# A change to a kernel

A Trainium2 kernel in raw Bass. Each change is traced through the code before it is run; then its result is given, and at the end why.

## The inputs

From the reference program:

~~~python
D_MODEL = 1024
BATCH = 1
SEQ = 256
DEPTH = 4
N_MIXERS = 3
N_A = (DEPTH + 2) // 3
N_B = (DEPTH + 1) // 3
N_C = DEPTH // 3
ATTN_GROUPS = ((128, 1), (512, 4), (2048, 16))
N_GROUPS = len(ATTN_GROUPS)
HEADS_PER_GROUP = 16
HEAD_DIM = 64
ROT_DIM = HEAD_DIM // 4
ROPE_THETA = 500000.0
QKV_WIDTH = 3 * N_GROUPS * HEADS_PER_GROUP * HEAD_DIM
ATTN_OUT_WIDTH = HEADS_PER_GROUP * HEAD_DIM
SC_WIDTH = 3
CONF_CONV_WIDTH = 31
FFN_DIM = 2816
FFN_CONV_WIDTH = 3
EPS_RMS = 1e-6
EPS_LN = 1e-5
NEG_INF = -1e30
DEPTH_2 = 1
N_META = 16
A_HEADS = 4
A_DK = 64
A_DV = 2 * A_DK
B_HEADS = 4
B_DQ = 128
B_DC = 256
B_DV = 128
IDX_HEADS = 8
IDX_DIM = 64
IDX_TOPK_MAX = 256
REL_BUCKETS = 32
REL_MAX_DIST = 128
N_BIAS_HEADS = A_HEADS + B_HEADS
D_FF = 2816
Q_BLOCK = 128
EPS = 1e-6
A_SCALE = A_DK ** -0.5
B_SCALE = B_DC ** -0.5
N_IN = sum(IN_SIZES)
IN_SPLITS = [int(v) for v in np.cumsum(IN_SIZES)[:-1]]
D_MIX = A_HEADS * A_DV + B_HEADS * B_DV
_drawn_inputs = setup_inputs
def setup_inputs(seed=0):
    out = dict(first_inputs(seed))
    for name, value in second_inputs(seed + 1).items():
        if name != "x":
            out[name + "_2"] = value
    return out
def setup_inputs(seed=0):
    import zlib
    import numpy as np
    out = dict(_drawn_inputs(seed))
    spreads = {}
    factors = {'cc_b_pw1': 7.819,
     'cc_b_dw': 3.794,
     'cc_ln_b': 7.971,
     'cc_b_pw2': 4.695,
     'rel_bias_2': 5.611,
     'ffn1_norm_2': 8.0,
     'mix_norm_2': 7.46,
     'a_q_norm_2': 8.0,
     'a_k_norm_2': 8.0,
     'a_lambda_q2_2': 26.448,
     'a_lambda_k2_2': 22.84,
     'a_subln_2': 200.0,
     'b_kv_norm_2': 8.0,
     'b_q_norm_2': 8.0,
     'ffn2_norm_2': 23.109,
     'a_lambda_q1_2': 8.0,
     'a_lambda_k1_2': 8.0}
    for name, (base, spread) in spreads.items():
        noise = np.random.default_rng([zlib.crc32(name.encode()), seed]).standard_normal(out[name].shape)
        drawn = base * np.exp(spread * noise) if base else spread * noise
        out[name] = __import__('jax').numpy.asarray(drawn.astype(out[name].dtype))
    for name, factor in factors.items():
        out[name] = (out[name] * factor).astype(out[name].dtype)
    return out
~~~

## The kernel

This version passes the check below. Parts that the changes do not touch are left out, as marked.

~~~python
import math
from contextlib import ExitStack
import numpy as np
import concourse.bass as bass
from concourse import mybir
F32 = mybir.dt.float32
F32R = mybir.dt.float32r
BF16 = mybir.dt.bfloat16
I32 = mybir.dt.int32
ALU = mybir.AluOpType
ACT = mybir.ActivationFunctionType
AX = mybir.AxisListType.X
P = 128
SEQ = 256
META = 16
TW = SEQ + META
QT = SEQ // P
D = 1024
KD = D // P
FF = 2816
KF = FF // P
# ... lines 22 to 32 left out
N_BIAS = 8
BUCKETS = 32
SKEW = 400
# ... lines 36 to 46 left out
C_IDENT, C_BLK, C_FREQ, C_SIGN, C_HOT, C_CAUSAL = 0, 128, 256, 257, 258, 258 + SKEW
C_MASK = C_CAUSAL + TW
C_END = C_MASK + 1152
def constants():
# ... lines 51 to 58 left out
    half = BUCKETS // 2
    for i in range(SKEW - 1):
        n = TW - 1 - i
        if n < 0:
            b = BUCKETS
        elif n < half:
            b = n
        else:
            large = np.float32(np.log(np.float32(n) / np.float32(half))) / np.float32(math.log(128 / half))
            b = min(half + int(np.float32(large * np.float32(half))), BUCKETS - 1)
        c[b, C_HOT + i] = 1.0
# ... lines 70 to 79 left out
TABLES = {"ffn_in": ACT.Silu, "swiglu": ACT.Silu, "cc_in": ACT.Sigmoid, "qk": ACT.Exp}
class Phase:
    def __init__(self, kind, n, kts, src, c0=META, w=SEQ, gain=0, bias=None, scale=1.0, layer=0, no=0):
        self.kind, self.n, self.kts, self.src = kind, n, kts, src
        self.spb = len(kts)
        self.c0, self.w = c0, w
        self.gain, self.bias, self.scale, self.layer, self.no = gain, bias, scale, layer, no
        self.s0, self.base, self.before, self.prev, self.nxt = 0, {}, None, None, None
def param_rows():
    return [
        ("mix_norm_pre", DEPTH * KD), ("mix_norm_post", DEPTH * KD), ("ffn_norm_pre", DEPTH * KD),
        ("ffn_norm_post", DEPTH * KD), ("ffn_w_conv", DEPTH * 3 * 2 * KF), ("sc_w_conv", 3 * KD),
# ... lines 92 to 105 left out
def build(nc, A, out, upto=99):
# ... lines 107 to 114 left out
    phases = []
# ... lines 116 to 125 left out
    for l in range(DEPTH):
        kind = l % 3
        gain = dict(gain=col["mix_norm_post"] + l * KD)
        phases.append(Phase("prenorm", 0, [], None, gain=col["mix_norm_pre"] + l * KD, c0=META, w=SEQ))
        if kind == 0:
            wq, wo = A["attn_w_qkv"][l // 3], A["attn_w_o"][l // 3]
            phases.append(Phase("qk", 12, K8, cols(wq, (0, SW), (512, 512))))
            phases.append(Phase("v", 6, K8, cols(wq, (6144, 6144 + SW), (512, 512)), no=attn_no))
            phases.append(Phase("attention", 0, [], None, no=attn_no))
            attn_no += 1
            phases.append(Phase("out", 2, K8, cols(wo, (0, SW), (512, 512)), bias=None, **gain))
        elif kind == 1:
            wi, wo = A["sc_w_in"][0], A["sc_w_out"][0]
            phases.append(Phase("sc_ch", 4, K8, cols(wi, (D, 2 * D), (SW, SW))))
            phases.append(Phase("sc_b", 2, K8, cols(wi, (0, SW), (512, 512))))
            phases.append(Phase("out", 2, K8, cols(wo, (0, SW), (512, 512)), bias=None, **gain))
        else:
            wi, wo = A["cc_w_pw1"][0], A["cc_w_pw2"][0]
            phases.append(Phase("cc_in", 4, K8, cols(wi, (D, 0), (SW, SW))))
            phases.append(Phase("cc_mid", 0, [], None))
            phases.append(Phase("out", 2, K8, cols(wo, (0, SW), (512, 512)), bias=col["cc_b_pw2"], **gain))
        phases.append(Phase("postnorm", 0, [], None, gain=None))
        phases.append(Phase("prenorm", 0, [], None, gain=col["ffn_norm_pre"] + l * KD, c0=META, w=SEQ))
        phases.append(Phase("ffn_in", 11, K8, cols(A["ffn_w_in"][l], (0, FF), (SW, SW)), layer=l))
        phases.append(Phase("out", 2, K22, ffn_out(A["ffn_w_out"][l]), bias=None,
                            gain=col["ffn_norm_post"] + l * KD))
        phases.append(Phase("postnorm", 0, [], None))
    marks = [i for i, ph in enumerate(phases) if ph.kind == "postnorm"]
    def swiglu(tag, c0, w):
        phases.append(Phase("prenorm", 0, [], None, gain=col[tag + "_norm_2"], c0=c0, w=w))
        g, u = kmajor(A[tag + "_w_gate_2"][0]), kmajor(A[tag + "_w_up_2"][0])
        phases.append(Phase("swiglu", 11, K8, lambda i, j: (g, u)[j][:, :, bass.ds(i * SW, SW)], c0=c0, w=w))
        phases.append(Phase("add", 2, K22, ffn_out(A[tag + "_w_down_2"][0]), c0=c0, w=w, scale=0.5))
    swiglu("ffn1", 0, TW)
    phases.append(Phase("prenorm", 0, [], None, gain=col["mix_norm_2"], c0=0, w=TW))
    win = kmajor(A["w_in_2"][0])
    z_cols = [0, 512, 1536, 2304]
    phases.append(Phase("z", 4, K8, lambda i, j: win[:, :, z_cols[i] + j * SW:z_cols[i] + (j + 1) * SW]))
    phases.append(Phase("ckv", 1, K8, lambda i, j: win[:, :, 2048:2304] if j == 0 else win[:, :, 2816:2888]))
    phases.append(Phase("va", 1, K8, lambda i, j: win[:, :, 1024 + j * SW:1024 + (j + 1) * SW]))
    phases.append(Phase("mix2", 0, [], None))
    phases.append(Phase("add", 2, K8, cols(A["w_out_2"][0], (0, SW), (512, 512)), c0=META, w=SEQ, scale=1.0))
    swiglu("ffn2", META, SEQ)
    if upto < 8:
        phases = phases[:marks[upto] + 1]
    elif upto < 11:
        adds = [i for i, ph in enumerate(phases) if ph.kind == "add"]
        phases = phases[:adds[upto - 8] + 1]
    s = 0
    count = dict(t=KD, da=2, db=2, mid=0, pre=0, post=0, hid=0, hh=0, h=KD, fm=2, fs=2, tap=0, ssq=2)
    previous = None
    streams = []
    for ph in phases:
        ph.s0 = s
        ph.base = dict(count)
# ... lines 181 to 186 left out
        if ph.kind == "prenorm":
            count["pre"] += 1
        if ph.kind == "postnorm":
            count["post"] += 1
            count["h"] += KD
        ph.follows = None
        ph.before = previous
        if ph.kind in ("add", "postnorm"):
# ... lines 195 to 197 left out
        if ph.kind in ("ffn_in", "swiglu"):
            count["hid"] += KF
            count["hh"] += KF
        if ph.kind == "ffn_in":
            count["fm"] += KF
            count["fs"] += KF
            count["tap"] += 2 * KF
        if ph.kind in ("attention", "sc_b", "cc_mid"):
            count["hid"] += KD
        if ph.kind in ("sc_b", "cc_mid"):
            count["hh"] += KD
        if ph.kind == "mix2":
            count["hid"] += 4
        if ph.kind == "out":
            count["ssq"] += KD
    for ph, after in zip(phases, phases[1:]):
        ph.follows, after.prior = after.kind, ph
    for prev, ph in zip(streams, streams[1:]):
        prev.nxt, ph.prev = ph, prev
    final = Phase("end", 0, [], None)
    final.base, final.before = count, previous
    n_par_loads = par_loads()
    with ExitStack() as ctx:
        def sb(name, shape, dt=F32):
            return ctx.enter_context(nc.sbuf_tensor(name, shape, dt))
        def sem(name):
            return ctx.enter_context(nc.semaphore(name))
# ... lines 225 to 228 left out
        base = nc.sbuf_base
        where = [base]
# ... lines 231 to 234 left out
        TILE = TW * 4
        R_A = region(2 * KD * TILE)
        R_M = region(2 * KD * TILE)
        R_H = region(2 * KF * TILE)
        R_Q = region(48 * SEQ * 4)
        fence = sb("fence", [P, (where[0] - base) // 4])
        def put(name, shape, offset, dt=F32):
            return nc.alloc_sbuf_tensor_at(name, shape, dt, offset=offset)
        a_hi = put("a_hi", [P, KD, TW], R_A, F32R)
        a_lo = put("a_lo", [P, KD, TW], R_A + KD * TILE, F32R)
        m_out = put("m_out", [P, KD, TW], R_M)
        work = put("work", [P, KD, TW], R_M + KD * TILE)
        hid_hi = put("hid_hi", [P, KF, TW], R_H, F32R)
        hid_lo = put("hid_lo", [P, KF, TW], R_H + KF * TILE, F32R)
        qk = put("qk", [P, 48, SEQ], R_Q)
        v_tok = [put(f"v_tok{t}", [P, 3072], R_H + t * KF * TILE + KD * TILE) for t in range(2)]
        roped = [put(f"roped{j}", [P, 6, SEQ], R_H + j * KF * TILE) for j in range(2)]
        prob = [put("prob0", [P, 384], R_A + 12 * SEQ * 4),
                put("prob1", [P, 768], R_A + 12 * SEQ * 4 + 384 * 4)]
        o_tok = put("o_tok", [P, 2, D], R_M)
        probT = [put(f"probT{j}", [P, 384], R_M + 2 * D * 4 + j * 384 * 4) for j in range(3)]
        rope_c = put("rope_c", [P, 3, SEQ], R_M + 2 * D * 4 + 3 * 384 * 4)
        rope_s = sb("rope_s", [P, 3, SEQ])
        cv = put("cv", [P, 4, SEQ], R_Q)
        sg = put("sg", [P, 2, TW], R_Q + 4 * SEQ * 4)
        hs = put("hs", [P, 2, TW], R_Q + 4 * SEQ * 4 + 2 * TILE)
        ch = put("ch", [P, 4, SEQ], R_Q + 4 * SEQ * 4 + 4 * TILE)
        y_sc = put("y_sc", [P, KD, SEQ], R_Q + 4 * SEQ * 4 + 4 * TILE + 4 * SEQ * 4)
        gpad = put("gpad", [P, KD, PAD + SEQ], R_Q + 8192)
        cacc = put("cacc", [P, KD, SEQ], R_Q + 8192 + KD * (PAD + SEQ) * 4)
        diag = put("diag", [P, len(CC_PE) * TAPS, P], R_H)
# ... lines 266 to 276 stand in the diff
        qlat = put("qlat", [P, 8, SEQ], o2)
        c_tok = put("c_tok", [P, 3, 256], o2 + 8 * SEQ * 4)
        va = put("va", [P, 3, 512], o2 + 8 * SEQ * 4 + 3072)
        uk = put("uk", [P, 4, 256], o2 + 8 * SEQ * 4 + 3072 + 6144)
        uv = put("uv", [P, 8, P], o2 + 8 * SEQ * 4 + 3072 + 6144 + 4096)
        tmp1 = put("tmp1", [P, 14, TW], R_H + KD * TILE)
        tmp2 = put("tmp2", [P, 14, TW], R_H + KF * TILE + KD * TILE)
        y_out = put("y_out", [P, 2, D], R_Q)
# ... lines 285 to 287 left out
        ones = sb("ones", [P, P])
# ... lines 289 to 306 left out
        relb = small[0:BUCKETS + 1, 32:40]
        iwq = sb("iwq", [P, 16])
        mark = sb("mark", [P, 27])
        warm = sb("warm", [P, 64])
        st2 = sb("st2", [P, 16])
        top8 = sb("top8", [P, 8])
        ps = ctx.enter_context(nc.psum_tensor("ps", [P, 8, 512], F32))
        raw_landed = [sem(f"raw_landed{j}") for j in range(2)]
# ... lines 315 to 320 stand in the diff
        start_set, chain, lam_exp, cc_silu = sem("start_set"), sem("chain"), sem("lam_exp"), sem("cc_silu")
        relw_ready, rel_done, skew_ready, skew_stored, bias_landed = (
            sem("relw_ready"), sem("rel_done"), sem("skew_ready"), sem("skew_stored"), sem("bias_landed"))
        trig_ready, lprod_ready, lam_done, lam_ready, mask_ready = (
            sem("trig_ready"), sem("lprod_ready"), sem("lam_done"), sem("lam_ready"), sem("mask_ready"))
        arg_ready = sem("arg_ready")
        sq_ready, sum_done, std_ready, rstd_ready, an_ready, ahi_ready, a_ready = (
            sem("sq_ready"), sem("sum_done"), sem("std_ready"), sem("rstd_ready"), sem("an_ready"),
            sem("ahi_ready"), sem("a_ready"))
        h_ready, mh_ready = sem("h_ready"), sem("mh_ready")
        ssq_ready, post_sum, post_std, post_rstd = (
            sem("ssq_ready"), sem("post_sum"), sem("post_std"), sem("post_rstd"))
        tap_ready, silu_ready, hid_mul, hid_hi_ready, hid_ready = (
            sem("tap_ready"), sem("silu_ready"), sem("hid_mul"), sem("hid_hi_ready"), sem("hid_ready"))
        rope_in, rope_mid, rope_t1, rope_ready = sem("rope_in"), sem("rope_mid"), sem("rope_t1"), sem("rope_ready")
        sc_done = [sem(f"scores_done{q}") for q in range(2)]
        mx_ready = [sem(f"max_ready{q}") for q in range(2)]
        ex_ready = [sem(f"exp_ready{q}") for q in range(2)]
        rv_ready = [sem(f"rinv_ready{q}") for q in range(2)]
        pt_done = [sem(f"turned{j}") for j in range(3)]
        pt_copied = [sem(f"turned_copied{j}") for j in range(3)]
        o_done = [sem(f"o_done{q}") for q in range(2)]
        o_drained = [sem(f"o_drained{q}") for q in range(2)]
        oT_done, oT_hi = sem("oT_done"), sem("oT_hi")
        out_done, out_copied, out_stored = sem("out_done"), sem("out_copied"), sem("out_stored")
        cc_sum, cc_stat, cc_mu, cc_norm = sem("cc_sum"), sem("cc_stat"), sem("cc_mu"), sem("cc_norm")
        cc_tap_pool, diag_ready, cc_product, cc_drained = (
            sem("cc_tap_pool"), sem("diag_ready"), sem("cc_product"), sem("cc_drained"))
        u_landed, tap_mid, sc_tap, cc_tap, tables_ready = (
            sem("u_landed"), sem("tap_mid"), sem("sc_tap"), sem("cc_tap"), sem("tables_ready"))
        oa_clamped, oa_sq, oa_sum, oa_var, oa_root, oa_out = (
            sem("oa_clamped"), sem("oa_sq"), sem("oa_sum"), sem("oa_var"), sem("oa_root"), sem("oa_out"))
        oa_hi, ob_hi, ob_lo = sem("oa_hi"), sem("ob_hi"), sem("ob_lo")
        iw_done, iw_ready = sem("iw_done"), sem("iw_ready")
        ql_done, ql_copied, qn_ready = sem("ql_done"), sem("ql_copied"), sem("qn_ready")
        gn_sq, gn_sum, gn_std, gn_rstd, gn_out = (
            sem("gn_sq"), sem("gn_sum"), sem("gn_std"), sem("gn_rstd"), sem("gn_out"))
        ct_done, ct_copied = sem("ct_done"), sem("ct_copied")
        ix_done, ix_relu, ix_used, sel_ready = sem("ix_done"), sem("ix_relu"), sem("ix_used"), sem("sel_ready")
        s2_done, s2_biased, s2_max, s2_exp, s2_prob = (
            sem("s2_done"), sem("s2_biased"), sem("s2_max"), sem("s2_exp"), sem("s2_prob"))
        t2_done, t2_copied, ol_done, ol_copied, o2_done, o2_copied = (
            sem("t2_done"), sem("t2_copied"), sem("ol_done"), sem("ol_copied"), sem("o2_done"), sem("o2_copied"))
        scratch = nc.dram_tensor("skew_scratch", (P, N_BIAS, SKEW), F32, kind="Internal").ap()
# ... lines 365 to 369 left out
        def slot_free(eng, ph, i, j):
# ... lines 371 to 373 left out
            if j == 1:
                eng.wait_ge(tile_done, i * 4 + ph.base["t"])
            elif j == 0 and first:
                if ph.prev.spb == 2:
                    eng.wait_ge(tile_done, ph.base["t"] - 2)
                else:
                    eng.wait_ge(mid_used, ph.base["mid"])
            elif j == 0 and ph.spb == 2:
                eng.wait_ge(tile_done, i * 4 + (ph.base["t"] - 2))
            elif j == 0:
                eng.wait_ge(mid_used, i * 4 + ph.base["mid"])
            elif j == 4:
                eng.wait_ge(tile_done, i * 4 + (ph.base["t"] + 2))
            else:
                eng.wait_ge(mid_used, i * 4 + (ph.base["mid"] + {2: 1, 3: 2, 5: 3}[j]))
        def h_wait(eng, ph, k):
            b = ph.before
            if b is None:
                eng.wait_ge(h_ready, ph.base["h"] - KD + k + 1)
            elif k % 4 < 2:
                eng.wait_ge(drained_a, b.base["da"] + 2 * (k // 4) + k % 2 + 1)
            else:
                eng.wait_ge(drained_b, b.base["db"] + 2 * (k // 4) + k % 2 + 1)
# ... lines 397 to 418 left out
        norms += [([z[:, 16, :], z[:, 17, :]], ones, 1.0 / 256, [par[:, gc:gc + 1], par[:, gc + 1:gc + 2]])]
        norms += [([qlat[:, 2 * t, :], qlat[:, 2 * t + 1, :]], ones, 1.0 / 256,
                   [par[:, gl:gl + 1], par[:, gl + 1:gl + 2]]) for t in range(4)]
        tiles_before = [sum(len(x[0]) for x in norms[:n]) for n in range(len(norms) + 1)]
        def gn_squares(act, n):
            for k, src in enumerate(norms[n][0]):
# ... lines 425 to 435 left out
        def gn_sums(pe, n):
# ... lines 437 to 440 left out
            for k, src in enumerate(srcs):
# ... lines 442 to 445 left out
        def gn_scale(dve, n):
            srcs, _, _, gains = norms[n]
            w = srcs[0].shape[-1]
            dve.wait_ge(gn_std, n + 1)
            dve.wait_ge(gn_out, tiles_before[n])
            dve.reciprocal(rstd[:, 0:w], std[:, 0:w]).then_inc(gn_rstd, 1)
            dve.wait_ge(gn_rstd, n + 1)
# ... lines 453 to 458 stand in the diff
            act.activation(warm[:, loaded[0]:loaded[0] + 1], ident[:, 0:1], func)
        def combo(c):
            return (c % 8) // 4, c % 4
        def scores_count(c):
            return 2 * (c + 1) if c < 8 else 16 + (c - 7)
        def mix2_scalar(act, B):
            act.wait_ge(drained_b, B["db"])
            act.wait_ge(drained_a, B["da"])
            for n in range(8):
                act.wait_ge(ql_done, n + 1)
                act.copy(qlat[:, n, :], ps[:, n % 4, 0:SEQ]).then_inc(ql_copied, 1)
# ... lines 470 to 477 left out
            for k, (k0, kn) in enumerate(KT):
                act.wait_ge(ct_done, k + 1)
                act.copy(c_tok[0:kn, k, :], ps[0:kn, k, 0:256]).then_inc(ct_copied, 1)
# ... lines 481 to 495 left out
            def high_b(c):
                q, head = combo(c)
                act.wait_ge(o2_done, c + 1)
                act.copy(hid_hi[:, 4 + head, q * P:(q + 1) * P], ps[:, 5, 0:P]).then_inc(ob_hi, 1)
            exps(0)
            exps(1)
            for c in range(16):
# ... lines 503 to 508 left out
                act.copy(p2T[0:META, 0, :], ps[0:META, 6, 0:P])
                act.copy(p2T[:, 1:2 + q, :], ps[:, 6, P:(2 + q) * P].rearrange("p (k t) -> p k t", t=P)
# ... lines 511 to 515 left out
                if c < 8:
                    act.wait_ge(o2_done, c + 1)
                    act.copy(o_a[:, head, q * P:(q + 1) * P], ps[:, 5, 0:P]).then_inc(o2_copied, 1)
                else:
                    act.wait_ge(ol_done, c - 7)
                    act.wait_ge(o2_done, c)
                    act.copy(olT, ps[:, 7, 0:2 * P].rearrange("p (c t) -> p c t", c=2)).then_inc(ol_copied, 1)
# ... lines 523 to 530 left out
            for t in range(4):
                act.wait_ge(oa_out, t + 1)
                act.copy(hid_hi[:, t, 0:SEQ], o_a[:, t, :]).then_inc(oa_hi, 1)
# ... lines 534 to 633 left out
        def mix2_tensor(pe, B):
# ... lines 635 to 646 left out
            for k, (k0, kn) in enumerate(KT):
# ... lines 648 to 676 left out
            def turn(c):
# ... lines 678 to 680 left out
                for k, (k0, kn) in enumerate(KT[:2 + q]):
                    mm = pe.transpose(ps[0:kn, 6, k * P:(k + 1) * P], p2[c % 2][:, k0:k0 + kn], ident[:])
                mm.then_inc(t2_done, 1)
            def values(c):
# ... lines 685 to 687 left out
                if c < 8:
                    pe.wait_ge(o2_copied, c)
                    for k, (_, kn) in enumerate(kts):
# ... lines 691 to 695 left out
                for f in range(2):
                    for k, (_, kn) in enumerate(kts):
# ... lines 698 to 710 left out
            for c in range(16):
# ... lines 712 to 717 left out
                if 8 <= c < 12:
                    pe.wait_ge(oa_sq, c - 7)
                    pe.wait_ge(oa_var, c - 8)
                    pe.matmul(ps[:, 4, 0:SEQ], ones[:], work[:, c - 8, 0:SEQ], start=True, stop=True
                              ).then_inc(oa_sum, 1)
            project(15)
        def load_params(eng, share, landed):
            row, n = 0, 0
            for name, rows in param_rows():
                src = A[name]
# ... lines 728 to 747 left out
        def _(sp):
            xv = A["x"][0].rearrange("(t p) d -> p t d", p=P)
            sp.dma_start(ident[:], A["const"][:, C_IDENT:C_IDENT + P]).then_inc(ident_landed, 16)
            sp.dma_start(x_stage[:], xv).then_inc(x_landed, 16)
            sp.dma_start(m_stage[:], A["meta_tokens_2"]).then_inc(x_landed, 16)
            cst = A["const"]
# ... lines 754 to 760 stand in the diff
            load_params(sp, 0, par_landed)
            sp.wait_ge(start_set, 1)
            sp.dma_start(relb[0:BUCKETS, :], A["rel_bias_2"]).then_inc(rel_landed, 16)
            for ph in phases:
                if not ph.n:
                    continue
                if ph.kind == "ckv":
                    sp.wait_ge(skew_stored, 16)
                    sp.wait_ge(tile_done, ph.prior.base["t"])
                    skew = bass.AP(scratch.tensor, P - 1, [[N_BIAS * SKEW - 1, P], [SKEW, N_BIAS], [1, TW]])
                    sp.dma_start(m_out[:], skew).then_inc(bias_landed, 16)
# ... lines 772 to 777 stand in the diff
                        sp.wait_ge(lo_ready, i * ph.spb + (ph.s0 + j - 1))
                    sp.dma_start(slab_view(raw, ph, j), src).then_inc(raw_landed[j % 2], 16)
                if ph.kind in ("z", "cc_in"):
                    for i in range(ph.n):
                        for j in range(ph.spb):
                            load(i, j)
# ... lines 784 to 789 left out
                if ph.n > lo + 1:
                    with sp.Fori(lo, ph.n) as i:
# ... lines 792 to 794 left out
                    for j in range(ph.spb):
                        load(lo, j)
            sp.wait_ge(out_copied, 4)
            sp.dma_start(out[0].rearrange("(t p) d -> p t d", p=P), y_out[:]).then_inc(out_stored, 16)
            sp.wait_ge(out_stored, 16)
        @block.scalar
# ... lines 801 to 807 stand in the diff
                act.wait_ge(par_turned, j + 1)
                w = min(512, n_par - 512 * j)
                act.copy(par[:, 512 * j:512 * j + w], ps[:, 4 + j, 0:w]).then_inc(par_ready, 1)
            act.wait_ge(arg_ready, 2)
            act.activation(trig[4][:], trig[2][:], ACT.Sin).then_inc(trig_ready, 1)
            act.activation(trig[5][:], trig[3][:], ACT.Sin).then_inc(trig_ready, 1)
            act.wait_ge(lam_done, 1)
            act.activation(lexp, ps[:, 5, 0:2], ACT.Exp).then_inc(lam_exp, 1)
            def split_hi(ph, i, j):
                act.wait_ge(raw_landed[j % 2], (i * (ph.spb // 2) + (ph.s0 // 2 + j // 2 + 1)) * 16)
                slot_free(act, ph, i, j)
                act.copy(slab_view(w_hi, ph, j), slab_view(raw, ph, j)).then_inc(hi_ready, 1)
            def split_ahead(ph, i, is_last):
                if not is_last:
                    split_hi(ph, i + 1, 0)
                elif ph.nxt is not None:
                    split_hi(ph.nxt, 0, 0)
            split_hi(streams[0], 0, 0)
            for ph in phases:
                B = ph.base
                if ph.kind == "prenorm":
# ... lines 829 to 831 left out
                        act.activation(work[:, k, 0:w], h[:, k, c0:c0 + w], ACT.Square).then_inc(sq_ready, 1)
                    act.wait_ge(sum_done, n + 1)
                    act.activation(std[:, 0:w], ps[:, 4, 0:w], ACT.Sqrt, bias=eps_rms, scale=1.0 / D
                                   ).then_inc(std_ready, 1)
                    if ph.follows in TABLES:
                        load_table(act, TABLES[ph.follows])
# ... lines 838 to 854 stand in the diff
                        for j in range(4):
                            if j == 2:
                                split_ahead(ph, i, is_last)
                            act.wait_ge(tile_done, i * 4 + (B["t"] + j + 1))
                            if ph.kind == "qk":
                                o = qk[:, bass.ds(i * 4 + j, 1), :].rearrange("p a t -> p (a t)")
# ... lines 861 to 867 left out
                            act.copy(o, src).then_inc(drained_a if j < 2 else drained_b, 1)
                    bodies(act, ph.n, body)
                elif ph.kind == "attention":
                    a0 = HEADS * ph.no + 1
# ... lines 872 to 887 left out
                    def copy_turned(j, n):
                        act.wait_ge(pt_done[j], n + (a0 + 1))
                        act.wait_ge(o_done[min(j, 1)], n + a0)
                        act.copy(probT[j][:], ps[:, 3 + j, 0:384]).then_inc(pt_copied[j], 1)
# ... lines 892 to 908 left out
                    for k in range(KD):
                        act.wait_ge(oT_done, KD * ph.no + k + 1)
                        act.copy(hid_hi[:, k, 0:SEQ], ps[:, 4 + k % 4, 0:SEQ]).then_inc(oT_hi, 1)
                elif ph.kind == "out":
                    load_table(act, ACT.Sqrt)
                    def drain(i, j):
# ... lines 915 to 919 left out
                        if ph.bias is None:
# ... lines 921 to 955 left out
                elif ph.kind == "ffn_in":
                    taps = col["ffn_w_conv"] + ph.layer * 3 * 2 * KF
                    def first_tap(i, j):
# ... lines 959 to 963 left out
                        g = par[:, bass.ds(i * 2 + (taps + 2 * 2 * KF + (j % 2) + (j // 2) * KF), 1)]
# ... lines 965 to 997 left out
                elif ph.kind == "sc_b":
                    def body(i, is_last):
                        split_hi(ph, i, 1)
                        for j in range(4):
# ... lines 1002 to 1005 left out
                            act.copy(hid_hi[:, i * 4 + j, 0:SEQ], work[:, i * 4 + j, 0:SEQ]).then_inc(hid_hi_ready, 1)
                    for i in range(ph.n):
                        body(i, i == ph.n - 1)
                elif ph.kind == "cc_mid":
                    for t, k in enumerate(CC_PE):
# ... lines 1011 to 1015 left out
                    for t, k in enumerate(CC_PE):
# ... lines 1017 to 1020 left out
                    act.activation(std[:, 0:SEQ], ps[:, 4, 0:SEQ], ACT.Copy, scale=1.0 / D).then_inc(cc_mu, 1)
# ... lines 1022 to 1025 left out
                    act.activation(std[:, 0:SEQ], ps[:, 5, 0:SEQ], ACT.Sqrt, bias=eps_ln, scale=1.0 / D
                                   ).then_inc(cc_mu, 1)
                    load_table(act, ACT.Silu)
                    for k in range(KD):
# ... lines 1030 to 1034 left out
                        act.copy(hid_hi[:, k, 0:SEQ], work[:, k, 0:SEQ]).then_inc(hid_hi_ready, 1)
                elif ph.kind == "ckv":
# ... lines 1037 to 1040 left out
                    for j in range(2):
                        act.wait_ge(tile_done, B["t"] + j + 1)
                        act.copy(z[:, 16 + j, :], ps[:, j, 0:TW]).then_inc(drained_a, 1)
# ... lines 1044 to 1048 left out
                    act.copy(z[0:HD, 18, :], ps[0:HD, 2, 0:TW])
                    act.copy(z[HD:P, 18, :], ps[0:HD, 2, 0:TW]).then_inc(drained_b, 1)
# ... lines 1051 to 1056 left out
                elif ph.kind == "va":
                    split_hi(ph, 0, 1)
                    for j in range(4):
# ... lines 1060 to 1063 left out
                        if j % 2 == 0:
                            act.copy(va[:, 1, c:c + SW], ps[:, j, 0:SW]).then_inc(drained_a if j < 2 else drained_b, 1)
                        else:
                            act.copy(va[:, 2, c:c + SW], ps[:, j, 0:SW])
                            act.copy(va[0:META, 0, c:c + SW], ps[0:META, j, SW:2 * SW]
# ... lines 1069 to 1074 left out
            for t in range(4):
                act.wait_ge(out_done, t + 1)
                act.copy(y_out[:, t // 2, (t % 2) * 512:(t % 2 + 1) * 512], ps[:, 4 + t, :]).then_inc(out_copied, 1)
        @block.vector
        def _(dve):
# ... lines 1080 to 1084 left out
            dve.memset(relb, NEG).then_inc(start_set, 1)
# ... lines 1086 to 1088 left out
            dve.memset(ones[:], 1.0).then_inc(start_set, 1)
            for k, s in enumerate(sc_done + mx_ready + ex_ready + rv_ready + pt_done + pt_copied + o_done
                                  + o_drained + [rope_in, rope_mid, rope_t1, rope_ready]):
                dve.memset(mark[:, 4 + k:5 + k], 0.0).then_inc(s, 1)
            dve.memset(mark[:, 0:1], 0.0).then_inc(drained_a, 2)
            dve.memset(mark[:, 1:2], 0.0).then_inc(drained_b, 2)
            dve.memset(mark[:, 2:3], 0.0).then_inc(ssq_ready, 2)
            dve.memset(mark[:, 3:4], 0.0).then_inc(hid_mul, 2)
            dve.memset(mark[:, 26:27], 0.0).then_inc(silu_ready, 2)
            for k in range(KD):
# ... lines 1099 to 1105 stand in the diff
            link(dve.tensor_scalar(trig[0][:], trig[1][:], 1.0 / TWO_PI, ROUND, ALU.mult, ALU.add))
            link(dve.tensor_scalar(trig[0][:], trig[0][:], ROUND, None, ALU.subtract))
            for part in (PI_A, PI_B, PI_C):
                link(dve.scalar_tensor_tensor(out=trig[1][:], in0=trig[0][:], scalar=-part, in1=trig[1][:],
                                              op0=ALU.mult, op1=ALU.add))
            edge = 3.1415925
            link(dve.tensor_scalar(trig[3][:], trig[1][:], math.pi / 2, None, ALU.add))
            link(dve.tensor_scalar(trig[0][:], trig[3][:], math.pi, -TWO_PI, ALU.is_gt, ALU.mult))
            link(dve.tensor_tensor(trig[3][:], trig[3][:], trig[0][:], ALU.add))
            dve.tensor_scalar(trig[2][:], trig[1][:], edge, -edge, ALU.min, ALU.max).then_inc(arg_ready, 1)
# ... lines 1116 to 1125 stand in the diff
            dve.tensor_copy(trc[:, 1, :], trig[5][:])
            dve.tensor_scalar(trc[:, 0, :], trig[5][:], 0.125, None, ALU.mult).then_inc(tables_ready, 1)
            dve.wait_ge(par_ready, 2)
            g0, b0 = col["mix_norm_post"] + 2 * KD, col["cc_b_pw2"]
            dve.tensor_tensor(bgain, par[:, g0:g0 + KD], par[:, b0:b0 + KD], ALU.mult)
            dve.tensor_scalar(sub08, par[:, col["a_subln_2"]:col["a_subln_2"] + 1], (1.0 - LAM_INIT) * OA_SCALE, None, ALU.mult)
# ... lines 1132 to 1139 left out
            def split_ahead(ph, i, is_last):
                if not is_last:
                    split_lo(ph, i + 1, 0)
                elif ph.nxt is not None:
                    split_lo(ph.nxt, 0, 0)
            def rope(no, p, part):
                n = p * 2 + part
                r0 = HEADS * no + 1
                src = qk[:].rearrange("p (a g e) t -> p a g e t", a=2, g=3)[:, part, :, bass.ds(p, 1), :
# ... lines 1149 to 1157 left out
            for ph in phases:
                B = ph.base
                if ph.kind == "prenorm":
# ... lines 1161 to 1168 left out
                elif ph.kind == "postnorm":
# ... lines 1170 to 1175 left out
                elif ph.kind == "v":
                    def body(i, is_last):
                        if is_last:
                            dve.wait_ge(drained_a, B["da"])
                            dve.wait_ge(drained_b, B["db"])
                            rope(ph.no, 0, 0)
                        split_lo(ph, i, 1)
                        if is_last:
                            rope(ph.no, 0, 1)
                        split_ahead(ph, i, is_last)
                    bodies(dve, ph.n, body)
                elif ph.kind in ("ckv", "va"):
                    first = 0 if ph.kind == "ckv" else 4
                    split_lo(ph, 0, 1)
                    gn_scale(dve, first)
                    split_ahead(ph, 0, True)
# ... lines 1192 to 1197 stand in the diff
                        split_ahead(ph, i, is_last)
                    bodies(dve, ph.n, body)
                elif ph.kind == "add":
                    w = ph.w
                    def add(i, j):
                        dve.wait_ge(tile_done, i * 4 + (B["t"] + j + 1))
# ... lines 1204 to 1220 left out
                elif ph.kind == "attention":
                    a0 = HEADS * ph.no + 1
# ... lines 1223 to 1237 left out
                    rope(ph.no, 1, 0)
                    def body(i, is_last):
                        for m in range(4):
# ... lines 1241 to 1246 left out
                            if not (is_last and m >= 1):
                                rope(ph.no, i * 2 + (m + 3) // 2, (m + 3) % 2)
# ... lines 1249 to 1251 left out
                    for k in range(KD):
                        dve.wait_ge(oT_hi, KD * ph.no + k + 1)
                        dve.tensor_tensor(hid_lo[:, k, 0:SEQ], ps[:, 4 + k % 4, 0:SEQ], hid_hi[:, k, 0:SEQ].bitcast(F32),
                                          ALU.subtract).then_inc(hid_ready, 1)
                elif ph.kind == "ffn_in":
                    taps = col["ffn_w_conv"] + ph.layer * 3 * 2 * KF
                    def tap(i, j, back):
                        g = par[:, bass.ds(i * 2 + (taps + (2 - back) * 2 * KF + (j % 2) + (j // 2) * KF), 1)]
# ... lines 1260 to 1274 left out
                elif ph.kind in ("swiglu", "cc_in"):
# ... lines 1276 to 1278 left out
                    def body(i, is_last):
# ... lines 1280 to 1282 left out
                        for j in range(2):
                            dve.wait_ge(tile_done, i * 4 + (B["t"] + 3 + j))
                            if ph.kind == "swiglu":
                                dve.wait_ge(hid_ready, i * 2 + (B["hid"] + j - 1))
# ... lines 1287 to 1331 left out
                elif ph.kind == "cc_mid":
# ... lines 1333 to 1338 left out
                    with dve.Fori(0, TAPS - 1) as j:
                        for c, k in enumerate(CC_DVE):
# ... lines 1341 to 1354 left out
        def _(pool):
            load_params(pool, 2, par_landed_pool)
            for ph in phases:
                B = ph.base
                if ph.kind == "prenorm":
# ... lines 1360 to 1364 left out
                elif ph.kind == "postnorm":
# ... lines 1366 to 1380 left out
                elif ph.kind in ("ffn_in", "swiglu"):
                    w = ph.w
                    def body(i, is_last):
                        for j in range(2):
# ... lines 1385 to 1396 left out
                            pool.tensor_tensor(lo, hs[:, j, 0:w], hi.bitcast(F32), ALU.subtract).then_inc(hid_ready, 1)
                    bodies(pool, ph.n, body)
                elif ph.kind == "cc_in":
# ... lines 1400 to 1403 left out
                    for j in range(TAPS):
                        g = [par[:, w0 + j * KD + k:w0 + j * KD + k + 1] for k in CC_POOL]
                        if j == 0:
                            for c, k in enumerate(CC_POOL):
# ... lines 1408 to 1411 left out
                        for c, k in enumerate(CC_POOL):
# ... lines 1413 to 1417 left out
                        for c, k in enumerate(CC_POOL):
# ... lines 1419 to 1422 left out
                elif ph.kind in ("sc_b", "cc_mid"):
                    for k in range(KD):
                        pool.wait_ge(hid_hi_ready, B["hh"] + k + 1)
                        pool.tensor_tensor(hid_lo[:, k, 0:SEQ], work[:, k, 0:SEQ], hid_hi[:, k, 0:SEQ].bitcast(F32),
                                           ALU.subtract).then_inc(hid_ready, 1)
                elif ph.kind == "attention":
                    r0 = HEADS * ph.no + 1
                    def rope(p, slot, part):
                        n = p * 2 + part
                        src = qk[:].rearrange("p (a g e) t -> p a g e t", a=2, g=3)[:, part, :, bass.ds(p, 1), :
# ... lines 1433 to 1441 left out
                    pool.wait_ge(drained_a, ph.prior.base["da"])
                    pool.wait_ge(drained_b, ph.prior.base["db"])
# ... lines 1444 to 1451 left out
                    a0 = HEADS * ph.no + 1
                    bodies(pool, 4, body)
                elif ph.kind == "mix2":
                    for t in range(4):
                        pool.wait_ge(oa_hi, t + 1)
                        pool.tensor_tensor(hid_lo[:, t, 0:SEQ], o_a[:, t, :], hid_hi[:, t, 0:SEQ].bitcast(F32),
                                           ALU.subtract).then_inc(hid_ready, 1)
        @block.tensor
        def _(pe):
# ... lines 1461 to 1479 left out
            pe.matmul(ps[:, 5, 0:2], ones[0:HD, :], lprod, start=True, stop=True).then_inc(lam_done, 1)
# ... lines 1481 to 1484 left out
            def bank_free(ph, i, j):
                if j < 2:
                    pe.wait_ge(drained_a, i * 2 + (ph.base["da"] + j - 1))
                else:
                    pe.wait_ge(drained_b, i * 2 + (ph.base["db"] + j - 3))
            def slab_split(ph, i, j):
                pe.wait_ge(lo_ready, i * ph.spb + (ph.s0 + j + 1))
            for ph in phases:
                B = ph.base
                if ph.kind == "prenorm":
                    n, w = B["pre"], ph.w
                    for k in range(KD):
# ... lines 1497 to 1505 stand in the diff
                        for j in range(4):
                            if j % 2 == 0:
                                slab_split(ph, i, j // 2)
                            bank_free(ph, i, j)
                            c = slice((j % 2) * P, (j % 2 + 1) * P)
                            for k in range(KD):
                                if j == 0:
                                    pe.wait_ge(a_ready, KD * (B["pre"] - 1) + k + 1)
                                mm = mm3(ps[:, j, 0:w], w_hi[j // 2][:, k, c], w_lo[j // 2][:, k, c],
                                         a_hi[:, k, 0:w], a_lo[:, k, 0:w], k == 0, k == KD - 1)
                            mm.then_inc(tile_done, 1)
# ... lines 1517 to 1530 stand in the diff
                                slab_split(ph, i, j // 2)
                            bank_free(ph, i, j)
                            c = slice((j % 2) * P, (j % 2 + 1) * P)
                            for k in range(KD):
                                mm = mm3(ps[:, j, 0:SW], a_hi[:, k, c], a_lo[:, k, c],
                                         w_hi[j // 2][:, k, :], w_lo[j // 2][:, k, :], k == 0, k == KD - 1)
                            mm.then_inc(tile_done, 1)
                elif ph.kind in ("out", "add"):
                    if ph.kind == "add" and ph.spb == 2:
                        pe.wait_ge(hid_ready, B["hid"])
                        pe.wait_ge(ob_lo, 8)
                    w = ph.w
                    if ph.spb == 2:
                        with pe.Fori(0, ph.n) as i:
                            for j in range(4):
# ... lines 1546 to 1549 left out
                                for k in range(KD):
                                    if j == 0 and ph.kind == "out":
                                        pe.wait_ge(hid_ready, B["hid"] - KD + k + 1)
# ... lines 1553 to 1555 left out
                    else:
                        with pe.Fori(0, ph.n) as i:
                            for pair in range(2):
                                k0 = 0
                                for part in range(3):
# ... lines 1561 to 1563 left out
                                    for t in range(2):
# ... lines 1565 to 1568 left out
                                        for k in range(kn):
                                            if j == 0:
                                                pe.wait_ge(hid_ready, B["hid"] - KF + k0 + k + 1)
                                            mm = mm3(ps[:, j, 0:w], w_hi[s % 2][:, k, c], w_lo[s % 2][:, k, c],
                                                     hid_hi[:, k0 + k, 0:w], hid_lo[:, k0 + k, 0:w],
                                                     k0 + k == 0, k0 + k == KF - 1)
# ... lines 1575 to 1611 left out
                elif ph.kind == "attention":
                    a0 = HEADS * ph.no + 1
                    def scores(q, n, slot, half):
# ... lines 1615 to 1618 left out
                        for g, (bank, c) in enumerate(outs):
# ... lines 1620 to 1634 left out
                    def values(j, n, head):
# ... lines 1636 to 1639 left out
                        for b in range(3):
                            blk = b + (3 if j == 2 else 0)
                            g, kt = (blk, 0) if q == 0 else (blk // 2, blk % 2)
                            mm = pe.matmul(ps[:, 6 + q, 0:HD], probT[j][:, b * P:(b + 1) * P],
                                           v_tok[kt][:, bass.ds(head * HD + g * D, HD)],
# ... lines 1645 to 1672 left out
                    for k in range(KD):
                        if k >= 4:
                            pe.wait_ge(hid_ready, B["hid"] + k - 3)
# ... lines 1676 to 1678 left out
                elif ph.kind == "cc_mid":
                    pe.wait_ge(drained_b, B["db"])
                    for t, k in enumerate(CC_PE):
# ... lines 1682 to 1689 left out
                    for k in range(KD):
                        mm = pe.matmul(ps[:, 4, 0:SEQ], ones[:], cacc[:, k, :], start=(k == 0), stop=(k == KD - 1))
                    mm.then_inc(cc_sum, 1)
                    for k in range(KD):
                        pe.wait_ge(cc_norm, k + 1)
                        mm = pe.matmul(ps[:, 5, 0:SEQ], ones[:], work[:, k, 0:SEQ], start=(k == 0), stop=(k == KD - 1))
# ... lines 1696 to 1712 left out
def kernel(**inputs):
# ... lines 1714 to 1718 left out
    for name in _INS + ["const"]:
        a = constants() if name == "const" else _np.ascontiguousarray(inputs[name])
        arrays[f"in_{name}_dram"] = a
        args[name] = nc.dram_tensor(f"in_{name}_dram", a.shape, mybir.dt.from_np(a.dtype), kind="ExternalInput").ap()
    out = nc.dram_tensor("out_0_dram", (1, SEQ, D), F32, kind="ExternalOutput").ap()
# ... lines 1724 to 1726 left out
~~~

## The check

Each version is built for the chip and then run in the instruction-level simulator with its race detector on. The run must end, and the outputs must be finite and agree with the reference within bounds. A version can fail by a data race, a semaphore race, a deadlock, NaN or inf, wrong values, a read of memory that it has not written, or a refusal by the build. The simulator fills memory that was never written with NaN and refuses most reads of bytes that still belong to an earlier tile.

## Change 1, to the kernel above

~~~diff
--- before.py
+++ after.py
@@ -266,11 +266,11 @@
         p_stage = put("p_stage", [P, 8, P], R_M)
         x_stage = put("x_stage", [P, 2, D], R_Q)
         m_stage = put("m_stage", [META, D], R_Q + 8 * D)
-        skew_stage = put("skew_stage", [P, N_BIAS, SKEW], R_H + KF * TILE + KD * TILE)
+        skew_stage = put("skew_stage", [P, N_BIAS, SKEW], R_Q + 26 * D)
         trig = [put(f"trig{j}", [P, SEQ], R_Q + 25 * D + j * D) for j in range(6)]
         pos_i = put("pos_i", [P, SEQ], R_Q + 32 * D, I32)
-        hot = put("hot", [BUCKETS + 1, SKEW], R_H + KD * TILE)
-        relw = put("relw", [BUCKETS + 1, N_BIAS, P], R_H + KD * TILE + SKEW * 4)
+        hot = put("hot", [BUCKETS + 1, SKEW], R_Q + 39 * D)
+        relw = put("relw", [BUCKETS + 1, N_BIAS, P], R_Q + 41 * D)
         mask_f = put("mask_f", [P, 1152], R_Q + 40 * D)
         z = put("z", [P, 20, TW], R_Q)
         o2 = R_Q + 20 * TILE
@@ -315,6 +315,7 @@
         hi_ready, lo_ready, mid_used = sem("hi_ready"), sem("lo_ready"), sem("mid_used")
         tile_done, drained_a, drained_b = sem("tile_done"), sem("drained_a"), sem("drained_b")
         x_landed, ident_landed, const_landed = sem("x_landed"), sem("ident_landed"), sem("const_landed")
+        hot_landed = sem("hot_landed")
         par_landed, par_landed_pool = sem("par_landed"), sem("par_landed_pool")
         pos_landed, lam_landed, rel_landed = sem("pos_landed"), sem("lam_landed"), sem("rel_landed")
         consts_cast, par_turned, par_ready = sem("consts_cast"), sem("par_turned"), sem("par_ready")
@@ -453,6 +454,28 @@
             for src, g in zip(srcs, gains):
                 dve.scalar_tensor_tensor(out=src, in0=src, scalar=g, in1=rstd[:, 0:w], op0=ALU.mult,
                                          op1=ALU.mult).then_inc(gn_out, 1)
+        attn = [n for n, ph in enumerate(phases) if ph.kind == "attention"][0]
+        rel_phase = phases[attn + 1]
+        last_qk = [ph for ph in phases if ph.kind == "qk"][-1]
+        gaps = [ph for ph in phases[attn:] if ph.kind in ("prenorm", "postnorm")][:3]
+        rel_heads = [(0, 1, 2), (3, 4, 5), (6, 7)]
+        def rel_sums(pe, ph):
+            if ph in gaps:
+                pe.wait_ge(relw_ready, 1)
+                pe.wait_ge(hot_landed, 16)
+                for k in rel_heads[gaps.index(ph)]:
+                    if k >= 3:
+                        pe.wait_ge(skew_ready, k - 2)
+                    pe.matmul(ps[:, 5 + k % 3, 0:SKEW - 1], relw[:, k, :], hot[:, 0:SKEW - 1],
+                              start=True, stop=True).then_inc(rel_done, 1)
+        def rel_copies(act, ph):
+            if ph in gaps:
+                for k in rel_heads[gaps.index(ph)]:
+                    act.wait_ge(rel_done, k + 1)
+                    act.copy(skew_stage[:, k, 0:SKEW - 1], ps[:, 5 + k % 3, 0:SKEW - 1]).then_inc(skew_ready, 1)
+                if ph is gaps[-1]:
+                    act.wait_ge(skew_ready, N_BIAS)
+                    act.dma_start(scratch[:, :, 0:SKEW - 1], skew_stage[:, :, 0:SKEW - 1]).then_inc(skew_stored, 16)
         loaded = [0]
         def load_table(act, func):
             loaded[0] += 1
@@ -754,7 +777,6 @@
             sp.dma_start(blk64[:], cst[:, C_BLK:C_BLK + P]).then_inc(const_landed, 16)
             sp.dma_start(freq, cst[:, C_FREQ:C_FREQ + 2]).then_inc(const_landed, 16)
             sp.dma_start(mask_f[:], cst[:, C_MASK:C_MASK + 1152]).then_inc(const_landed, 16)
-            sp.dma_start(hot[:, 0:SKEW - 1], cst[0:BUCKETS + 1, C_HOT:C_HOT + SKEW - 1]).then_inc(const_landed, 16)
             sp.dma_start(pos_i[:], A["positions"].to_broadcast([P, SEQ])).then_inc(pos_landed, 16)
             for k, name in enumerate(("a_lambda_q1_2", "a_lambda_q2_2", "a_lambda_k1_2", "a_lambda_k2_2")):
                 sp.dma_start(lvec[:, k:k + 1], A[name].rearrange("a d -> d a")).then_inc(lam_landed, 16)
@@ -772,6 +794,10 @@
                     sp.dma_start(tmp2[:, 0, :], A["const"][:, C_CAUSAL:C_CAUSAL + TW]).then_inc(bias_landed, 16)
                     sp.dma_start(uk[:], A["b_w_uk_2"][0].rearrange("h d c -> d h c")).then_inc(u_landed, 16)
                     sp.dma_start(uv[:], A["b_w_uv_2"][0].rearrange("h (c p) d -> p (h c) d", p=P)).then_inc(u_landed, 16)
+                if ph is rel_phase:
+                    sp.wait_ge(hid_ready, ph.base["hid"])
+                    sp.dma_start(hot[:, 0:SKEW - 1], A["const"][0:BUCKETS + 1, C_HOT:C_HOT + SKEW - 1]
+                                 ).then_inc(hot_landed, 16)
                 def load(i, j, first=False):
                     src = ph.src(i, j)
                     if not first:
@@ -801,7 +827,7 @@
         def _(act):
             load_params(act, 1, par_landed)
             act.wait_ge(ident_landed, 16)
-            act.wait_ge(const_landed, 64)
+            act.wait_ge(const_landed, 48)
             act.copy(identb[:], ident[:]).then_inc(consts_cast, 1)
             act.copy(maskb[:], mask_f[:]).then_inc(consts_cast, 1)
             for j in range(2):
@@ -838,17 +864,14 @@
                     for k in range(KD):
                         act.wait_ge(an_ready, KD * n + k + 1)
                         act.copy(a_hi[:, k, 0:w], work[:, k, 0:w]).then_inc(ahi_ready, 1)
+                    rel_copies(act, ph)
                 elif ph.kind == "postnorm":
                     act.wait_ge(post_sum, B["post"] + 1)
                     act.activation(std[:, 0:SEQ], ps[:, 4, 0:SEQ], ACT.Sqrt, bias=eps_rms, scale=1.0 / D
                                    ).then_inc(post_std, 1)
+                    rel_copies(act, ph)
                 elif ph.kind in ("qk", "v", "z"):
-                    if ph.kind == "v" and ph.no == 0:
-                        for k in range(N_BIAS):
-                            act.wait_ge(rel_done, k + 1)
-                            act.copy(skew_stage[:, k, 0:SKEW - 1], ps[:, 6 + k % 2, 0:SKEW - 1]).then_inc(skew_ready, 1)
-                        act.wait_ge(skew_ready, N_BIAS)
-                        act.dma_start(scratch[:, :, 0:SKEW - 1], skew_stage[:, :, 0:SKEW - 1]).then_inc(skew_stored, 16)
+                    if ph is last_qk:
                         act.wait_ge(skew_stored, 16)
                     def body(i, is_last):
                         split_hi(ph, i, 1)
@@ -1099,7 +1122,7 @@
                 dve.wait_ge(tile_done, k + 1)
                 dve.tensor_copy(h[:, k, :], ps[:, k % 4, 0:TW]).then_inc(h_ready, 1)
             dve.wait_ge(ident_landed, 16)
-            dve.wait_ge(const_landed, 64)
+            dve.wait_ge(const_landed, 48)
             dve.wait_ge(pos_landed, 16)
             link(dve.tensor_copy(trig[0][:], pos_i[:]))
             link(dve.tensor_scalar(trig[1][:], trig[0][:], freq[:, 0:1], None, ALU.mult))
@@ -1116,10 +1139,6 @@
             dve.tensor_scalar(trig[3][:], trig[3][:], edge, -edge, ALU.min, ALU.max).then_inc(arg_ready, 1)
             dve.wait_ge(lam_landed, 64)
             dve.tensor_tensor(lprod, lvec[:, 0:2], lvec[:, 2:4], ALU.mult).then_inc(lprod_ready, 1)
-            dve.wait_ge(rel_landed, 16)
-            for k in range(N_BIAS):
-                last_rel = dve.tensor_scalar(relw[:, k, :], ones[0:BUCKETS + 1, :], relb[:, k:k + 1], None, ALU.mult)
-            last_rel.then_inc(relw_ready, 1)
             dve.wait_ge(trig_ready, 2)
             link(dve.tensor_scalar(trs[:, 1, :], trig[4][:], freq[:, 1:2], None, ALU.mult))
             dve.tensor_scalar(trs[:, 0, :], trs[:, 1, :], 0.125, None, ALU.mult)
@@ -1192,6 +1211,12 @@
                     for n in range(first + 1, first + 4):
                         gn_scale(dve, n)
                 elif ph.kind in ("qk", "z", "out"):
+                    if ph is rel_phase:
+                        dve.wait_ge(hid_ready, B["hid"])
+                        dve.wait_ge(rel_landed, 16)
+                        for k in range(N_BIAS):
+                            op = dve.tensor_scalar(relw[:, k, :], ones[0:BUCKETS + 1, :], relb[:, k:k + 1], None, ALU.mult)
+                        op.then_inc(relw_ready, 1)
                     def body(i, is_last):
                         for j in range(1, ph.spb):
                             split_lo(ph, i, j)
@@ -1497,9 +1522,11 @@
                         pe.wait_ge(sq_ready, KD * n + k + 1)
                         mm = pe.matmul(ps[:, 4, 0:w], ones[:], work[:, k, 0:w], start=(k == 0), stop=(k == KD - 1))
                     mm.then_inc(sum_done, 1)
+                    rel_sums(pe, ph)
                 elif ph.kind == "postnorm":
                     pe.wait_ge(ssq_ready, B["ssq"])
                     pe.matmul(ps[:, 4, 0:SEQ], ones[:], ssq[:, 0:SEQ], start=True, stop=True).then_inc(post_sum, 1)
+                    rel_sums(pe, ph)
                 elif ph.kind in ("qk", "sc_ch", "sc_b", "cc_in", "ffn_in", "swiglu", "z"):
                     w = TW if ph.kind == "z" else ph.w
                     def body(i):
@@ -1517,14 +1544,6 @@
                     with pe.Fori(0, ph.n) as i:
                         body(i)
                 elif ph.kind == "v":
-                    if ph.no == 0:
-                        pe.wait_ge(relw_ready, 1)
-                        pe.wait_ge(const_landed, 64)
-                        for k in range(N_BIAS):
-                            if k >= 2:
-                                pe.wait_ge(skew_ready, k - 1)
-                            pe.matmul(ps[:, 6 + k % 2, 0:SKEW - 1], relw[:, k, :], hot[:, 0:SKEW - 1],
-                                      start=True, stop=True).then_inc(rel_done, 1)
                     with pe.Fori(0, ph.n) as i:
                         for j in range(4):
                             if j % 2 == 0:
~~~

### Trace

1. The hunks, in order.
- Layout: `skew_stage` to `R_Q + 26 * D`, `hot` to `R_Q + 39 * D`, `relw` to `R_Q + 41 * D`; all three leave R_H.
- New semaphore `hot_landed`.
- New helpers `rel_sums` (PE, banks 5 to 7) and `rel_copies` (ACT), with `rel_phase`, `last_qk`, `gaps` and `rel_heads`.
- SP start: the `hot` load is removed, so `const_landed` gets three increments of 16.
- SP phase loop: at `rel_phase`, a wait on `hid_ready`, then the `hot` load.
- ACT: `const_landed` 64 to 48; `rel_copies` in prenorm and postnorm; the old block in "v" is removed; the `skew_stored` wait moves to `last_qk`.
- DVE: `const_landed` 48; the `relw` writes move from start-up to `rel_phase`.
- PE: `rel_sums` in prenorm and postnorm; the old block in "v" is removed.

2. Layout in bytes, with D = 1024. R_Q holds 48*256*4 = 49152. `skew_stage` is 8*400*4 = 12800, so it covers 26624 to 39424. `hot` is 1600, covering 39936 to 41536. `relw` is 8*128*4 = 4096, covering 41984 to 46080. The three are disjoint and inside the region. No new region space is taken.

3. Who else uses those bytes? At start-up `trig` (25D to 31D), `pos_i` (32D) and `mask_f` (from 40D) do; in layer 0 `qk` does. The new tensors are first written at `rel_phase` or later. In layers 0 to 2, `sg`, `hs` and `ch` end at 12544 and `y_sc` at 20736. `cacc` starts at 8192 + 8*(PAD+256)*4; the line with PAD is left out, but any PAD up to 64 leaves it ending below 26624. Layer 3's qk writes the whole region again, and `if ph is last_qk: act.wait_ge(skew_stored, 16)` precedes those copies. Closed by that line.

4. Phase indices. `attn` is layer 0's attention, so `rel_phase` is layer 0's mixer "out" (n = 2). `gaps` are layer 0's mixer postnorm, its ffn prenorm and its ffn postnorm. Eight heads come out as 3 + 3 + 2 in banks 5 + k % 3: 5, 6, 7, 5, 6, 7, 5, 6. For k = 3 PE waits `skew_ready` 1 (head 0 copied), for k = 7 it waits 5 (head 4, also bank 6). Bank reuse among the new matmuls is ordered. ACT waits `rel_done` k + 1 before each copy.

5. Counts on `const_landed`: `blk64`, `freq` and `mask_f` give 48, and both printed waits ask for 48. PE's wait for 64 is removed with its block. Other waiters, if any, are in lines left out.

6. `relw` on DVE: `dve.wait_ge(rel_landed, 16)` keeps the read of `relb` after its load, and `ones` was set at the start. `hid_ready` at the out's base means that attention's output is finished, so `qk` has been read. Whether another user of `small` takes columns 32:40 in between is in lines left out. As printed, the DVE order holds.

7. Now SP's new wait. The code at `rel_phase` is `sp.wait_ge(hid_ready, ph.base["hid"])`, then the `hot` DMA, and only after it comes `def load(i, j, first=False)` with the calls that fetch this phase's weight slabs. What is the value? `ph.base = dict(count)` is taken with hid starting at 0; attention adds KD = 8 after its own base. So the out has base hid = 8. `hid_ready` is not among the semaphores primed by `memset`. Its first eight increments come from DVE's end of attention, after `dve.wait_ge(oT_hi, KD * ph.no + k + 1)`. PE's out agrees: it waits `B["hid"] - KD + k + 1`, that is 1 to 8. SP therefore stops until layer 0's attention has completely ended.

8. Does anything before the end of attention need the out's first slab? ACT in the "v" phase, last trip: `if j == 2: split_ahead(ph, i, is_last)`. With `is_last` this calls `split_hi(ph.nxt, 0, 0)`. `streams` links the phases with slabs; attention has empty `kts` and `src` None and cannot be split, so v's `nxt` is the out. `split_hi` begins with `act.wait_ge(raw_landed[j % 2], ...)`.

9. Numbers. The qk phase has 12*2 = 24 slabs and v has 6*2 = 12, so the out has s0 = 36. ACT waits `raw_landed[0]` >= (0 + 18 + 0 + 1)*16 = 304. SP has issued for j = 0 twelve loads in qk and six in v, giving 18*16 = 288. The nineteenth is the out's `load(0, 0)`, placed behind the new wait on SP's stream.

10. Could SP fetch that slab earlier, during v? Lines 784 to 789 are left out. The printed `load` takes `ph.src(i, j)` of the current phase and waits with that phase's `s0`. The z and cc_in branch loads from i = 0 within its own phase, and the common branch runs `sp.Fori(lo, ph.n)` over its own trips. ACT's look-ahead is thus fed by SP entering the next phase early. The existing ckv gate waits only on `ph.prior.base["t"]`, the count at the start of z, which is reached before z's last trip. The new gate waits instead for the end of attention, which lies after v.

11. Following the cycle. SP waits for `hid_ready` 8, which DVE raises at the end of attention. DVE needs `oT_hi` from ACT's attention code. ACT is still in v's last trip, before its copies for j = 2 and 3, waiting for 304 on `raw_landed[0]`. SP would raise it only past its wait. DVE is held too: its own v `split_ahead` asks for the low half of the same slab, and it cannot reach attention either. The Trainium skill's hang page describes this as an unsatisfiable set of semaphore waits.

12. Remaining places. DVE's wait on `hid_ready` at `rel_phase` follows its own increments in its stream, so alone it would pass. PE's waits for `relw_ready` and `hot_landed` in the first postnorm come after the stall. Banks 5 to 7 against neighbouring drains in the gaps would matter only later. Nothing changed in start-up, qk or early v gives an earlier fault in the printed lines.

13. Weighing. The circular wait holds on every schedule and is met in layer 0, before any new matmul runs. The bank and `small` questions come later and are only possible. The forecast is that the run hangs with SP on `hid_ready` and ACT on `raw_landed[0]`.

Verdict before the run: it deadlocks (chance of passing: 4 in 100).

### Result

The version deadlocked.

~~~text
DeadlockException: Deadlock detected!
simulate(): machine quiescent with 7 timeline(s) still parked — deadlock:
  Core 0: DVE waits for ACT, ACT waits for SP, SP waits for PL, PL waits for DVE.
  The program has branches, so an instruction said to be still to come may never run.
  Core 0: DVE is stuck at I-4320 (TensorTensor, kernel.py:1157): hi_ready (Sem102) is 36 and must be >= 37. ACT I-1190 (TensorCopy, kernel.py:845) would add 1, but comes 1 instruction after I-1189, where ACT is stuck; 143 more instructions would add to it.
  Core 0: ACT is stuck at I-1189 (EventSemaphore, just before kernel.py:845): raw_landed0 (Sem100) is 288 and must be >= 304. SP I-192 (DMACopy, kernel.py:805) would add 16, but comes 5 instructions after I-177, where SP is stuck; 42 more instructions would add to it.
  Core 0: SP is stuck at I-177 (DMACopy, kernel.py:799): hid_ready (Sem152) is 0 and must be >= 8. PL I-7059 (TensorTensor, kernel.py:1422) would add 1, but comes 76 instructions after I-6879, where PL is stuck; 59 more instructions would add to it.
  Core 0: PL is stuck at I-6879 (TensorTensor, kernel.py:1465): rope_mid (Sem154) is 3 and must be >= 4. DVE I-4331 (StreamShuffle, kernel.py:1174) would add 1, but comes 7 instructions after I-4320, where DVE is stuck; 13 more instructions would add to it.
  Core 0: PE is stuck at I-8401 (EventSemaphore, just before kernel.py:1639): drained_b (Sem107) is 36 and must be >= 37. ACT I-1192 (TensorCopy, kernel.py:891) would add 1, but comes 2 instructions after I-1189, where ACT is stuck; 97 more instructions would add to it.
~~~

## Trying a fix

Steps 7 to 11 found this fault: SP stands at hid_ready 0 of 8, so ACT sees raw_landed0 at 288 of 304 and DVE hi_ready at 36 of 37. A repair must keep the wait but queue it behind the slabs of rel_phase; the next streaming phase does so.

~~~diff
--- before.py
+++ after.py
@@ -795,5 +795,5 @@
                     sp.dma_start(uk[:], A["b_w_uk_2"][0].rearrange("h d c -> d h c")).then_inc(u_landed, 16)
                     sp.dma_start(uv[:], A["b_w_uv_2"][0].rearrange("h (c p) d -> p (h c) d", p=P)).then_inc(u_landed, 16)
-                if ph is rel_phase:
+                if ph is rel_phase.nxt:
                     sp.wait_ge(hid_ready, ph.base["hid"])
                     sp.dma_start(hot[:, 0:SKEW - 1], A["const"][0:BUCKETS + 1, C_HOT:C_HOT + SKEW - 1]
~~~

The gate now stands at layer 0's ffn_in, where base hid is still 8. SP gets there after the out's last load, which needs low halves that DVE splits after attention, so no cycle returns. PE's first postnorm waits on hot_landed, which no longer depends on PE passing that point. Left-out uses of banks 5 to 7, of small and of R_Q remain the risk, hidden so far, but the printed lines show no conflict. Chance of passing: 83 in 100.

The patched version passed the check.

The run confirms that moving the gate and the `hot` load to layer 0's ffn_in cures the deadlock; the patched version was not run on a chip. It keeps the change and gives up only an earlier `hot` load. The forecast's "no longer depends" is wrong: `hot_landed` hung on the end of attention, at no time on PE passing the first postnorm. SP's arrival there rests partly on left-out loop lines. The try's "must" is too strong: of the loads behind the gate, its release needs, by the printed lines, only the first slab of the `out`, and the wait could also stand on a queue that issues no slab loads.

## Why change 1 failed

The rule comes from the code and the message: a gate may not precede, on the same queue, a load that its own release needs. Before the change these lines were safe because `hot` was loaded at start-up, with no gate for it in the slab stream. A chip would hang too: the Trainium skill's hang page lists unsatisfiable semaphore waits.

The trace in hindsight. The forecast was right, by the real cause, and steps 7 to 9 decided it. Step 3 has one slip: "any PAD up to 64 leaves it ending below 26624". At PAD = 64, `cacc` ends at exactly 26624 (8192 + 10240 + 8192), still without overlap. Step 10 has another: it says that the ckv gate waits only on `ph.prior.base["t"]`, but the printed gate also has `sp.wait_ge(skew_stored, 16)`; the verdict does not rest on it. Steps 8 and 10 rested partly on left-out lines for what `streams` holds and for SP's loop; the message bears out both readings. The trace named no second fault; its open doubts on banks and `small` lie after the stall, and in the simulator the patched version met no fault there.

To carry over. When a wait is added to a queue that issues loads, find every consumer of the loads behind it, including look-ahead from the previous streaming phase. Check that the wait's release needs none of those loads.
